# A change to a kernel

A Trainium2 kernel in Tile for eight cores. Each change is traced through the code before it is run; then its result is given, and at the end why.

## The inputs

From the reference program:

~~~python
D_MODEL = 1024
BATCH = 1
SEQ = 1024
DEPTH = 1
HEAD_DIM = 64
N_Q_HEADS = 8
N_KV_HEADS = 2
GROUP = N_Q_HEADS // N_KV_HEADS
WINDOW = 128
BLOCK = 128
ATTN_WIDTH = N_Q_HEADS * HEAD_DIM
KV_WIDTH = N_KV_HEADS * HEAD_DIM
CONV_WIDTH_CH = 512
CONV_TAPS = 3
MIX_WIDTH = ATTN_WIDTH + CONV_WIDTH_CH
IN_WIDTH = ATTN_WIDTH + 2 * KV_WIDTH + 3 * CONV_WIDTH_CH
D_FF = 2816
EPS = 1e-6
NEG_INF = -1e30
kernel_name = "hybrid_swa_sink_shortconv_convffn"
_drawn_inputs = setup_float32
def setup_float32(seed: int = 0) -> dict:
    key = jax.random.key(0)
    ks = jax.random.split(key, 16)
    f = jnp.float32
    L = DEPTH
    def gain(k, n):
        return jnp.ones((L, n), f) + 0.05 * jax.random.normal(k, (L, n), f)
    return {
        "x": jax.random.normal(ks[0], (BATCH, SEQ, D_MODEL), f),
        "attn_norm_w": gain(ks[1], D_MODEL),
        "w_in": jax.random.normal(ks[2], (L, D_MODEL, IN_WIDTH), f) * D_MODEL ** -0.5,
        "q_norm_w": gain(ks[3], HEAD_DIM),
        "k_norm_w": gain(ks[4], HEAD_DIM),
        "sinks": 0.5 * jax.random.normal(ks[5], (L, N_Q_HEADS), f),
        "conv_mix_w": jax.random.normal(ks[6], (L, CONV_TAPS, CONV_WIDTH_CH), f) * CONV_TAPS ** -0.5,
        "attn_out_norm_w": gain(ks[7], ATTN_WIDTH),
        "conv_out_norm_w": gain(ks[8], CONV_WIDTH_CH),
        "w_out": jax.random.normal(ks[9], (L, MIX_WIDTH, D_MODEL), f) * MIX_WIDTH ** -0.5,
        "ffn_norm_w": gain(ks[10], D_MODEL),
        "w_up": jax.random.normal(ks[11], (L, D_MODEL, 2 * D_FF), f) * D_MODEL ** -0.5,
        "ffn_conv_w": jax.random.normal(ks[12], (L, CONV_TAPS, 2 * D_FF), f) * CONV_TAPS ** -0.5,
        "w_down": jax.random.normal(ks[13], (L, D_FF, D_MODEL), f) * D_FF ** -0.5,
    }
def setup_float32(seed=0):
    import zlib
    import numpy as np
    out = dict(_drawn_inputs(seed))
    spreads = {}
    factors = {'sinks': 8.0}
    for name, (base, spread) in spreads.items():
        noise = np.random.default_rng([zlib.crc32(name.encode()), seed]).standard_normal(out[name].shape)
        drawn = base * np.exp(spread * noise) if base else spread * noise
        out[name] = __import__('jax').numpy.asarray(drawn.astype(out[name].dtype))
    for name, factor in factors.items():
        out[name] = (out[name] * factor).astype(out[name].dtype)
    return out
def setup_inputs():
    return {k: jnp.asarray(v).astype(jnp.bfloat16) for k, v in setup_float32(0).items()}
~~~

## The kernel

This version passes the check below.

~~~python
import numpy as np
import ml_dtypes
from concourse import bass, mybir
from concourse.libnrt import (
    PhysicalAddress,
    get_dma_mask_from_physical,
    logical_to_physical_core_id,
)
BF = mybir.dt.bfloat16
F32 = mybir.dt.float32
ALU = mybir.AluOpType
ACTF = mybir.ActivationFunctionType
AX = mybir.AxisListType
ET = mybir.EngineType
EPS = 1e-6
NEG = -1e30
def input_shard_spec():
    hb = "hbm"
    return {
        "sinks": (None, hb),
        "conv_mix_w": (None, None, hb),
        "attn_out_norm_w": (None, hb),
        "conv_out_norm_w": (None, hb),
        "w_down": (None, hb, None),
    }
C_MASK0, C_MASK1, C_COL = 128, 384, 640
def _tables():
    q = np.arange(128)[:, None]
    k = np.arange(256)[None, :]
    rel = q + 128 - k
    band = (rel >= 0) & (rel < 128)
    tab = np.zeros((4, 128, 642), np.float32)
    tab[:, :, 0:128] = np.eye(128)
    for s in range(4):
        tab[s, :, C_MASK0:C_MASK1] = np.where(band & ((k >= 128) | (s > 0)), 0.0, NEG)
        tab[s, :, C_MASK1:C_COL] = np.where(band, 0.0, NEG)
        tab[s, :, C_COL] = s > 0
    return tab.astype(ml_dtypes.bfloat16)
def _peer(arm, rank):
    base = arm.logical - arm.logical % 8
    phys = logical_to_physical_core_id(base + rank, 0, trn_type="TRN2")
    pa = PhysicalAddress.from_phys(phys)
    return pa, get_dma_mask_from_physical(arm.pa.phys, phys)
def kernel(tc, ins, outs):
    nc = tc.nc
    out = outs[0][0]
    x_d = ins["x"][0]
    win_d = ins["w_in"][0].rearrange("(kt p) f -> p kt f", p=128)
    wup_d = ins["w_up"][0].rearrange("(kt p) f -> p kt f", p=128)
    wdn_d = ins["w_down"][0].rearrange("(j p) f -> p j f", p=128)
    wout_d = ins["w_out"][0]
    tab_d = nc.inline_tensor(_tables(), name="const_tab")
    def rank_vals(eng):
        pid = eng.partition_id()
        h = pid % 2
        s = pid // 2
        return h, s
    sp_h, sp_s = rank_vals(nc.sync)
    gp_h, gp_s = rank_vals(nc.gpsimd)
    dv_h, dv_s = rank_vals(nc.vector)
    ac_h, ac_s = rank_vals(nc.scalar)
    from contextlib import ExitStack
    with ExitStack() as es:
        sb = es.enter_context(tc.sbuf_pool(name="sb", bufs=1))
        wk = es.enter_context(tc.sbuf_pool(name="wk", bufs=2))
        jk = es.enter_context(tc.sbuf_pool(name="jk", bufs=1))
        fw = es.enter_context(tc.sbuf_pool(name="fw", bufs=3))
        pbig = es.enter_context(tc.psum_pool(name="pbig", bufs=2))
        pone = es.enter_context(tc.psum_pool(name="pone", bufs=4))
        T = lambda shape, dt, name: sb.tile(shape, dt, name=name)
        ssr = [T([128, 8, 2], F32, f"ssr{t}") for t in range(2)]
        pr = [T([128, 1024], BF, f"pr{t}") for t in range(2)]
        hal = T([128, 8, 16], BF, "hal")
        dr = [T([128, 512], BF, f"dr{t}") for t in range(2)]
        gath = [T([128, 8, 512], BF, f"gath{t}") for t in range(2)]
        ctab = T([128, 642], BF, "ctab")
        ident = ctab[:, 0:128]
        mask = [ctab[:, C_MASK0:C_MASK1], ctab[:, C_MASK1:C_COL]]
        valid_t = T([128, 1], F32, "valid_t")
        ones = T([128, 1], BF, "ones")
        sinkb = T([128, 4], F32, "sinkb")
        prm = T([94, 128], BF, "prm")
        gA = T([128, 94], F32, "gA")
        gB = gA[:, 18:94]
        gqk = T([128, 1], F32, "gqk")
        x = [T([128, 1024], BF, f"x{t}") for t in range(3)]
        def load(eng, out_, in_):
            return eng.dma_start(out=out_, in_=in_)
        load(nc.scalar, ctab[:], tab_d[bass.ds(ac_s, 1), :, :].rearrange("a p f -> (a p) f"))
        load(nc.sync, x[1][:], x_d[bass.ds(sp_s * 256 + 128, 128), :])
        load(nc.scalar, x[0][:], x_d[bass.ds(ac_s * 256, 128), :])
        for i, nm in ((0, "attn_norm_w"), (8, "ffn_norm_w")):
            load(nc.gpsimd, prm[i : i + 8, :], ins[nm][0].rearrange("(k p) -> k p", p=128))
        for i, nm in ((16, "q_norm_w"), (17, "k_norm_w")):
            load(nc.gpsimd, prm[i : i + 1, :].rearrange("o (r d) -> o r d", r=2), ins[nm][0:1, :].unsqueeze(1).to_broadcast([1, 2, 64]))
        load(nc.gpsimd, prm[18:20, :], ins["attn_out_norm_w"][0].rearrange("(k p) -> k p", p=128))
        load(nc.gpsimd, prm[20:22, :], ins["conv_out_norm_w"][0].rearrange("(k p) -> k p", p=128))
        load(nc.gpsimd, prm[22:28, :], ins["conv_mix_w"][0].rearrange("t (k p) -> (t k) p", p=128))
        load(nc.gpsimd, sinkb[:], ins["sinks"][0].partition_broadcast(128))
        for a in range(2):
            for t3 in range(3):
                r0 = 28 + a * 33 + t3 * 11
                load(
                    nc.gpsimd,
                    prm[r0 : r0 + 11, :],
                    ins["ffn_conv_w"][0, t3, bass.ds(gp_h * 1408 + a * 2816, 1408)].rearrange("(j p) -> j p", p=128),
                )
        nc.gpsimd.memset(ones[:], 1.0)
        nc.vector.tensor_copy(valid_t[:], ctab[:, C_COL : C_COL + 1])
        valid = valid_t[:]
        wqkv = T([128, 8, 384], BF, "wqkv")
        wcv = T([128, 8, 768], BF, "wcv")
        wo = T([128, 4, 1024], BF, "wo")
        wup = [T([128, 8, 1408], BF, f"wup{a}") for a in range(2)]
        wdn = T([128, 11, 1024], BF, "wdn")
        nc.sync.dma_start(out=wqkv[:, :, 256:320], in_=win_d[:, :, bass.ds(sp_h * 64 + 512, 64)])
        nc.sync.dma_start(out=wqkv[:, :, 320:384], in_=win_d[:, :, bass.ds(sp_h * 64 + 640, 64)])
        nc.sync.dma_start(out=wqkv[:, :, 0:256], in_=win_d[:, :, bass.ds(sp_h * 256, 256)])
        nc.sync.dma_start(
            out=x[2][:],
            in_=x_d[bass.ds(((sp_s * 2 + 7) % 8) * 128, 128), :],
        )
        for i, c0 in enumerate((1280, 1792, 768)):
            nc.sync.dma_start(out=wcv[:, :, i * 256 : i * 256 + 256], in_=win_d[:, :, bass.ds(sp_h * 256 + c0, 256)])
        for i in range(2):
            nc.sync.dma_start(
                out=wo[:, i * 2 : i * 2 + 2, :],
                in_=wout_d[bass.ds(sp_h * 256 + i * 512, 256), :].rearrange("(k p) f -> p k f", p=128),
            )
        paced = []
        def paced_load(out_, in_):
            d = nc.sync.dma_start(out=out_, in_=in_)
            if len(paced) >= 3:
                tc.add_manual_dep(
                    d.ins,
                    paced[-3].ins.name,
                    mybir.DependencyInfo(mybir.DependencyClass.Sync, mybir.DependencyReason.DATA),
                    reason="bounded load backlog",
                )
            paced.append(d)
        for j0 in range(0, 11, 2):
            nj = min(2, 11 - j0)
            for a in range(2):
                paced_load(
                    wup[a][:, :, j0 * 128 : (j0 + nj) * 128],
                    wup_d[:, :, bass.ds(sp_h * 1408 + (a * 2816 + j0 * 128), nj * 128)],
                )
        for q in range(2):
            c0 = (1 - sp_h) * 512 if q == 0 else sp_h * 512
            for j0 in range(0, 11, 4):
                nj = min(4, 11 - j0)
                paced_load(wdn[:, j0 : j0 + nj, q * 512 : q * 512 + 512], wdn_d[:, j0 : j0 + nj, bass.ds(c0, 512)])
        pA = pone.tile([128, 94], BF, name="pA", tag="one")
        nc.tensor.transpose(pA[:], prm[:], ident[0:94, 0:94])
        nc.vector.tensor_copy(gA[:], pA[:])
        nc.vector.tensor_tensor(gqk[:], gA[:, 16:17], gA[:, 17:18], ALU.mult)
        hT = T([128, 8, 384], BF, "hT")
        kbd = T([128, 2, 384], BF, "kbd")
        vv = T([128, 3, 64], BF, "vv")
        nc.gpsimd.memset(kbd[:], 0.0)
        h2T = T([128, 8, 258], BF, "h2T")
        eps = T([128, 1], F32, "eps")
        nc.gpsimd.memset(eps[:], EPS)
        mhalf = T([128, 1], F32, "mhalf")
        nc.gpsimd.memset(mhalf[:], -0.5)
        def rsqrt_act(dst, src, scale):
            nc.scalar.activation(dst, src, ACTF.Ln, scale=scale, bias=eps[:])
            nc.scalar.activation(dst, dst, ACTF.Exp, scale=-0.5)
        def rsqrt_pool(dst, src, scale):
            nc.vector.tensor_scalar(dst, src, scale, EPS, ALU.mult, ALU.add)
            nc.gpsimd.tensor_tensor(dst, dst, mhalf[:], ALU.pow)
        def rows_to_T(xt, ss, rsqrt, gain, dstT, tok0, extra=None):
            r = wk.tile([128, 1], F32, name="r")
            rsqrt(r[:], ss[:], 1.0 / 1024)
            dg = wk.tile([128, 128], BF, name="dg")
            nc.vector.tensor_scalar(dg[:], ident, r[:], None, ALU.mult)
            if extra is not None:
                dg2 = wk.tile([128, 128], BF, name="dg2")
                nc.vector.tensor_scalar(dg2[:], dg[:], extra, None, ALU.mult)
                dg = dg2
            ps = pbig.tile([128, 8, 128], F32, name="psT", tag="big")
            for k in range(8):
                nc.tensor.matmul(ps[:, k, :], lhsT=xt[:, k * 128 : k * 128 + 128], rhs=dg[:], start=True, stop=True)
            nc.vector.tensor_tensor(
                dstT[:, 0:4, tok0 : tok0 + 128],
                ps[:, 0:4, :],
                gain[:, 0:4].unsqueeze(2).to_broadcast([128, 4, 128]),
                ALU.mult,
            )
            for k in range(4, 8):
                nc.scalar.activation(dstT[:, k, tok0 : tok0 + 128], ps[:, k, :], ACTF.Copy, scale=gain[:, k : k + 1])
        def stage_x(t):
            junk = jk.tile([128, 1024], BF, name="junk")
            ss = wk.tile([128, 1], F32, name="ss")
            nc.scalar.activation(junk[:], x[t][:], ACTF.Square, accum_out=ss[:])
            tok0 = (t + 1) * 128 if t < 2 else 0
            rows_to_T(x[t], ss, rsqrt_act, gA[:, 0:8], hT, tok0, extra=valid if t == 2 else None)
        qTs = [T([128, 2, 128], BF, f"qT{t}") for t in range(2)]
        def stage_qkv(t):
            blk = t + 1 if t < 2 else 0
            tok0 = blk * 128
            c0 = 0 if t < 2 else 256
            ps = pone.tile([128, 384], F32, name="psq", tag="one")
            for k in range(8):
                nc.tensor.matmul(
                    ps[:, c0:384], lhsT=hT[:, k, tok0 : tok0 + 128], rhs=wqkv[:, k, c0:384], start=(k == 0), stop=(k == 7)
                )
            nh = 5 if t < 2 else 1
            f0 = 0 if t < 2 else 256
            sq = wk.tile([128, 5, 64], F32, name="sq")
            nc.scalar.activation(sq[:, 0:nh, :], ps[:, f0:320].rearrange("p (a d) -> p a d", d=64), ACTF.Square)
            nc.scalar.activation(vv[:, blk, :], ps[:, 320:384], ACTF.Copy)
            s5 = wk.tile([128, 5], F32, name="s5")
            nc.vector.tensor_reduce(s5[:, 0:nh], sq[:, 0:nh, :], AX.X, ALU.add)
            r5 = wk.tile([128, 5], F32, name="r5")
            rsqrt_act(r5[:, 0:nh], s5[:, 0:nh], 1.0 / 64)
            qk = wk.tile([128, 6, 64], BF, name="qk")
            a0 = 0 if t < 2 else 4
            nc.vector.tensor_tensor(
                qk[:, a0:5, :],
                ps[:, f0:320].rearrange("p (a d) -> p a d", d=64),
                r5[:, 0:nh].unsqueeze(2).to_broadcast([128, nh, 64]),
                ALU.mult,
            )
            nc.scalar.activation(qk[:, 5, :], ps[:, 256:320], ACTF.Copy, scale=r5[:, nh - 1 : nh])
            pt = pone.tile([128, 3, 128], BF, name="pt", tag="one")
            for i in range(0 if t < 2 else 2, 3):
                nc.tensor.transpose(pt[:, i, :], qk[:, 2 * i : 2 * i + 2, :].rearrange("p a d -> p (a d)"), ident)
            for i in range(2):
                pp = slice(i * 64, i * 64 + 64)
                nc.vector.tensor_scalar(kbd[pp, i, tok0 : tok0 + 128], pt[pp, 2, :], gqk[pp, :], None, ALU.mult)
            if t < 2:
                nc.scalar.activation(qTs[t][:], pt[:, 0:2, :], ACTF.Copy)
        aT = [T([128, 2, 128], BF, f"aT{t}") for t in range(2)]
        ssl = [T([128, 2], F32, f"ssl{t}") for t in range(2)]
        def stage_att(t):
            k0 = t * 128
            S = pbig.tile([128, 4, 256], F32, name="S", tag="big")
            m4 = wk.tile([128, 4], F32, name="m4")
            nm = wk.tile([128, 4], F32, name="nm")
            l4 = wk.tile([128, 4], F32, name="l4")
            P = wk.tile([128, 4, 256], BF, name="P")
            for hp in range(2):
                hs = slice(2 * hp, 2 * hp + 2)
                nc.tensor.matmul(S[:, hs, :], lhsT=qTs[t][:, hp, :], rhs=kbd[:, :, k0 : k0 + 256], start=True, stop=False)
                nc.tensor.matmul(
                    S[:, hs, :], lhsT=ident, rhs=mask[t].unsqueeze(1).to_broadcast([128, 2, 256]), start=False, stop=True
                )
                nc.vector.tensor_reduce(m4[:, hs], S[:, hs, :], AX.X, ALU.max)
                nc.vector.scalar_tensor_tensor(nm[:, hs], m4[:, hs], -0.125, nsink[:, hs], ALU.mult, ALU.min)
                for hd in (2 * hp, 2 * hp + 1):
                    nc.scalar.activation(
                        P[:, hd, :], S[:, hd, :], ACTF.Exp, bias=nm[:, hd : hd + 1], scale=0.125, accum_out=l4[:, hd : hd + 1]
                    )
            e4 = wk.tile([128, 4], F32, name="e4")
            nc.vector.tensor_tensor(e4[:], sinkb[:], nm[:], ALU.add)
            nc.scalar.activation(e4[:], e4[:], ACTF.Exp)
            nc.vector.tensor_tensor(l4[:], l4[:], e4[:], ALU.add)
            rl = wk.tile([128, 4], F32, name="rl")
            nc.vector.reciprocal(rl[:], l4[:])
            pP = pone.tile([128, 4, 2, 128], BF, name="pP", tag="one")
            PT = wk.tile([128, 4, 2, 128], BF, name="PT")
            for hp in range(2):
                hs = slice(2 * hp, 2 * hp + 2)
                for hd in (2 * hp, 2 * hp + 1):
                    for j in range(2):
                        nc.tensor.transpose(pP[:, hd, j, :], P[:, hd, j * 128 : j * 128 + 128], ident)
            nc.vector.tensor_copy(PT[:, 0:2], pP[:, 0:2])
            nc.scalar.activation(PT[:, 2:4], pP[:, 2:4], ACTF.Copy)
            O = pone.tile([128, 4, 64], F32, name="O", tag="one")
            for hd in range(4):
                for j in range(2):
                    nc.tensor.matmul(O[:, hd, :], lhsT=PT[:, hd, j, :], rhs=vv[:, t + j, :], start=(j == 0), stop=(j == 1))
            a = wk.tile([128, 4, 64], BF, name="a")
            nc.vector.tensor_tensor(a[:], O[:], rl[:].unsqueeze(2).to_broadcast([128, 4, 64]), ALU.mult)
            junk = jk.tile([128, 256], BF, name="junk")
            nc.scalar.activation(
                junk[:], a[:].rearrange("p a d -> p (a d)"), ACTF.Square, accum_out=ssl[t][:, 0:1]
            )
            pa = pone.tile([128, 2, 128], BF, name="pa", tag="one")
            for i in range(2):
                nc.tensor.transpose(pa[:, i, :], a[:, 2 * i : 2 * i + 2, :].rearrange("p a d -> p (a d)"), ident)
            for i in range(2):
                nc.scalar.activation(aT[t][:, i, :], pa[:, i, :], ACTF.Copy, scale=gB[:, i : i + 1])
        cw = [T([128, 2, 128], BF, f"cw{t}") for t in range(2)]
        def stage_conv(t):
            tok0 = 128 + t * 128
            sqc = wk.tile([128, 2, 128], BF, name="sqc")
            for ct in range(2):
                ps = pone.tile([128, 3, 130], F32, name="psc", tag="one")
                for i in range(3):
                    lo = 2 if i == 2 else 0
                    for k in range(8):
                        nc.tensor.matmul(
                            ps[:, i, lo:130],
                            lhsT=wcv[:, k, i * 256 + ct * 128 : i * 256 + ct * 128 + 128],
                            rhs=hT[:, k, tok0 - 2 + lo : tok0 + 128],
                            start=(k == 0),
                            stop=(k == 7),
                        )
                z = wk.tile([128, 130], F32, name="z")
                zc = wk.tile([128, 130], F32, name="zc")
                nc.scalar.activation(zc[:], ps[:, 0, :], ACTF.Copy)
                nc.vector.tensor_tensor(z[:], zc[:], ps[:, 1, :], ALU.mult)
                y = wk.tile([128, 128], F32, name="y")
                w = lambda tap: gB[:, 4 + tap * 2 + ct : 5 + tap * 2 + ct]
                nc.scalar.activation(y[:], z[:, 2:130], ACTF.Copy, scale=w(2))
                nc.vector.scalar_tensor_tensor(y[:], z[:, 1:129], w(1), y[:], ALU.mult, ALU.add)
                nc.vector.scalar_tensor_tensor(y[:], z[:, 0:128], w(0), y[:], ALU.mult, ALU.add)
                c = wk.tile([128, 128], F32, name="c")
                nc.vector.tensor_tensor(c[:], y[:], ps[:, 2, 2:130], ALU.mult)
                nc.scalar.activation(sqc[:, ct, :], c[:], ACTF.Square)
                nc.scalar.activation(cw[t][:, ct, :], c[:], ACTF.Copy, scale=gB[:, 2 + ct : 3 + ct])
            psn = pone.tile([128, 1], F32, name="psn", tag="one")
            for ct in range(2):
                nc.tensor.matmul(psn[:], lhsT=sqc[:, ct, :], rhs=ones[:], start=(ct == 0), stop=(ct == 1))
            nc.vector.tensor_copy(ssl[t][:, 1:2], psn[:])
        Pb = [T([128, 1024], BF, f"Pb{t}") for t in range(2)]
        x1 = [T([128, 1024], BF, f"x1{t}") for t in range(2)]
        rr = [T([128, 2], F32, f"rr{t}") for t in range(2)]
        act = T([128, 11, 256], BF, "act")
        dsend = [T([128, 512], BF, f"dsend{t}") for t in range(2)]
        xr = [T([128, 512], F32, f"xr{t}") for t in range(2)]
        hsend = T([128, 8, 2], BF, "hsend")
        nsink = T([128, 4], F32, "nsink")
        nc.vector.tensor_scalar(nsink[:], sinkb[:], -1.0, None, ALU.mult)
        shared = [b[:] for b in (*ssr, *pr, hal, *dr, *gath)]
        cc = es.enter_context(tc.collective(replica_groups=[list(range(8))], shared_outs=shared, sems=10))
        (s_ss1, s_ss0, s_p1, s_p0, s_hal, s_d0, s_d1, s_f0, s_f1, s_f2) = cc.sems
        s_ss, s_p, s_d, s_f = (s_ss0, s_ss1), (s_p0, s_p1), (s_d0, s_d1), (s_f1, s_f0, s_f2)
        def to_pair(dst, src, sem):
            for arm in tc.SwitchCoreId([ET.Pool], n=128):
                pa, mask_ = _peer(arm, arm.logical % 8 ^ 1)
                cc.remote_dma(dst[:], src[:], remote_sem=sem, pid=pa.pnc, routing_id=pa.rid, dma_engine_mask=mask_)
            cc.wait_inc(sem, 16, acquire=[dst[:]])
        def to_all(dst, src, sem):
            n = cc.remote_dma_broadcast_einops(dst, src, remote_sem=sem, repeat="R p f -> S p R f")
            cc.wait_inc(sem, n, acquire=[dst])
        def stage_ss(t):
            to_all(ssr[t][:], ssl[t][:], s_ss[t])
            pair = [ssr[t][:, bass.ds(dv_s * 2 + i, 1), :].rearrange("p o f -> p (o f)") for i in range(2)]
            nc.vector.tensor_tensor(rr[t][:], pair[0], pair[1], ALU.add)
            rsqrt_act(rr[t][:], rr[t][:], 1.0 / 512)
        def stage_wout(t):
            psC = pbig.tile([128, 1024], F32, name="psC", tag="big")
            psA = pbig.tile([128, 1024], F32, name="psA", tag="big")
            for ps, lhs, w0 in ((psC, cw[t], 2), (psA, aT[t], 0)):
                for n in range(2):
                    for i in range(2):
                        nc.tensor.matmul(
                            ps[:, n * 512 : n * 512 + 512],
                            lhsT=lhs[:, i, :],
                            rhs=wo[:, w0 + i, n * 512 : n * 512 + 512],
                            start=(i == 0),
                            stop=(i == 1),
                        )
            for n in range(2):
                ns = slice(n * 512, n * 512 + 512)
                tmp = wk.tile([128, 512], F32, name="tmp")
                nc.scalar.activation(tmp[:], psC[:, ns], ACTF.Copy, scale=rr[t][:, 1:2])
                nc.vector.scalar_tensor_tensor(Pb[t][:, ns], psA[:, ns], rr[t][:, 0:1], tmp[:], ALU.mult, ALU.add)
        def stage_x1(t):
            to_pair(pr[t], Pb[t], s_p[t])
            nc.vector.tensor_tensor(x[t][:], x[t][:], Pb[t][:], ALU.add)
            ss2 = wk.tile([128, 2], F32, name="ss2")
            for n in range(2):
                ns = slice(n * 512, n * 512 + 512)
                nc.vector.tensor_tensor(x1[t][:, ns], x[t][:, ns], pr[t][:, ns], ALU.add)
                junk = jk.tile([128, 512], BF, name="junk")
                nc.scalar.activation(junk[:], x1[t][:, ns], ACTF.Square, accum_out=ss2[:, n : n + 1])
            ss = wk.tile([128, 1], F32, name="sss")
            nc.vector.tensor_tensor(ss[:], ss2[:, 0:1], ss2[:, 1:2], ALU.add)
            rows_to_T(x1[t], ss, rsqrt_pool, gA[:, 8:16], h2T, 2 + t * 128)
        def stage_halo():
            nc.vector.tensor_copy(hsend[:], h2T[:, :, 256:258])
            to_all(hal[:], hsend[:].rearrange("p a b -> p (a b)"), s_hal)
            nc.vector.tensor_scalar(
                h2T[:, :, 0:2],
                hal[:, bass.ds((dv_s * 2 + dv_h + 6) % 8, 1), :].rearrange("p o (a b) -> p (o a) b", b=2),
                valid,
                None,
                ALU.mult,
            )
        def gw(a, tap, j):
            c = 10 + a * 33 + tap * 11 + j
            return gB[:, c : c + 1]
        def stage_up(t):
            c0, n = (130, 128) if t == 1 else (0, 132)
            o0, m = (130, 126) if t == 1 else (0, 130)
            for j in range(11):
                ps = pone.tile([128, 2, 132], F32, name="psu", tag="one")
                for a in range(2):
                    for k in range(8):
                        nc.tensor.matmul(
                            ps[:, a, 0:n],
                            lhsT=wup[a][:, k, j * 128 : j * 128 + 128],
                            rhs=h2T[:, k, c0 : c0 + n],
                            start=(k == 0),
                            stop=(k == 7),
                        )
                tg = fw.tile([128, 2, 130], F32, name="tg")
                for a in range(2):
                    nc.scalar.activation(tg[:, a, 0:m], ps[:, a, 2 : 2 + m], ACTF.Copy, scale=gw(a, 2, j))
                    for tap in (1, 0):
                        nc.vector.scalar_tensor_tensor(
                            tg[:, a, 0:m], ps[:, a, tap : tap + m], gw(a, tap, j), tg[:, a, 0:m], ALU.mult, ALU.add
                        )
                sg = fw.tile([128, 130], F32, name="sg")
                nc.scalar.activation(sg[:, 0:m], tg[:, 0, 0:m], ACTF.Silu)
                eng = nc.vector if t == 1 else nc.gpsimd
                eng.tensor_tensor(act[:, j, o0 : o0 + m], sg[:, 0:m], tg[:, 1, 0:m], ALU.mult)
        def down_mm(ps, t, c0, n):
            for j in range(11):
                nc.tensor.matmul(
                    ps, lhsT=act[:, j, t * 128 : t * 128 + 128], rhs=wdn[:, j, c0 : c0 + n], start=(j == 0), stop=(j == 10)
                )
        def stage_down():
            for t in (1, 0):
                psP = pone.tile([128, 512], F32, name="psP", tag="one")
                down_mm(psP[:], t, 0, 512)
                nc.scalar.activation(dsend[t][:], psP[:], ACTF.Copy)
                to_pair(dr[t], dsend[t], s_d[t])
                nc.vector.tensor_tensor(xr[t][:], x1[t][:, bass.ds(dv_h * 512, 512)], dr[t][:], ALU.add)
            for t, c0, n in chunks:
                psO = pone.tile([128, 512], F32, name="psO", tag="one")
                down_mm(psO[:, 0:n], t, 512 + c0, n)
                nc.vector.tensor_tensor(gath[t][:, 0, c0 : c0 + n], psO[:, 0:n], xr[t][:, c0 : c0 + n], ALU.add)
            for arm in tc.SwitchCoreId([ET.Pool], n=128):
                me = arm.logical % 8
                if me:
                    pa, mask_ = _peer(arm, 0)
                    for i, (t, c0, n) in enumerate(chunks):
                        cc.remote_dma(
                            gath[t][:, me, c0 : c0 + n],
                            gath[t][:, 0, c0 : c0 + n],
                            remote_sem=s_f[i],
                            pid=pa.pnc,
                            routing_id=pa.rid,
                            dma_engine_mask=mask_,
                        )
                else:
                    for i, (t, c0, n) in enumerate(chunks):
                        inc = 0
                        for r in range(1, 8):
                            src = logical_to_physical_core_id(arm.logical + r, 0, trn_type="TRN2")
                            inc += bin(get_dma_mask_from_physical(src, arm.pa.phys)).count("1")
                        cc.wait_inc(s_f[i], inc, acquire=[gath[t][:, :, c0 : c0 + n]])
            ov = out.rearrange("(s t p) (hh c) -> t p s hh c", s=4, t=2, hh=2)
            for arm in tc.SwitchCoreId([ET.SP], n=128):
                if arm.logical % 8 == 0:
                    for t, c0, n in chunks:
                        for hh in range(2):
                            nc.sync.dma_start(
                                out=ov[t, :, :, hh, c0 : c0 + n],
                                in_=gath[t][:].rearrange("p (s h) c -> p s h c", h=2)[:, :, hh, c0 : c0 + n],
                            )
        chunks = ((1, 0, 512), (0, 0, 256), (0, 256, 256))
        stage_x(1)
        stage_x(0)
        stage_qkv(1)
        stage_qkv(0)
        stage_att(1)
        stage_conv(1)
        stage_x(2)
        stage_qkv(2)
        stage_ss(1)
        stage_wout(1)
        stage_att(0)
        stage_conv(0)
        stage_x1(1)
        stage_ss(0)
        stage_wout(0)
        stage_halo()
        stage_up(1)
        stage_x1(0)
        stage_up(0)
        stage_down()
~~~

## The check

Each version is built for the chip and then run in the instruction-level simulator with its race detector on. The run must end, and the outputs must be finite and agree with the reference within bounds. A version can fail by a data race, a semaphore race, a deadlock, NaN or inf, wrong values, a read of memory that it has not written, or a refusal by the build. The simulator fills memory that was never written with NaN and refuses most reads of bytes that still belong to an earlier tile. Tile gives a tile its slot at its first write; tiles of one tag take their slots in the order in which the code first writes them, while other ready work may be reordered; a deadlock over slots is found when the kernel is built.

## Change 1, to the kernel above

~~~diff
--- before.py
+++ after.py
@@ -79,32 +79,36 @@
         valid_t = T([128, 1], F32, "valid_t")
         ones = T([128, 1], BF, "ones")
         sinkb = T([128, 4], F32, "sinkb")
-        prm = T([94, 128], BF, "prm")
-        gA = T([128, 94], F32, "gA")
-        gB = gA[:, 18:94]
+        prmA = T([10, 128], BF, "prmA")
+        prmB = T([84, 128], BF, "prmB")
+        gA = T([128, 10], F32, "gA")
+        gB = T([128, 84], F32, "gB")
         gqk = T([128, 1], F32, "gqk")
         x = [T([128, 1024], BF, f"x{t}") for t in range(3)]
         def load(eng, out_, in_):
             return eng.dma_start(out=out_, in_=in_)
+        nc.scalar.preload_act_table_set("natural_log_exp_and_others")
         load(nc.scalar, ctab[:], tab_d[bass.ds(ac_s, 1), :, :].rearrange("a p f -> (a p) f"))
         load(nc.sync, x[1][:], x_d[bass.ds(sp_s * 256 + 128, 128), :])
         load(nc.scalar, x[0][:], x_d[bass.ds(ac_s * 256, 128), :])
-        for i, nm in ((0, "attn_norm_w"), (8, "ffn_norm_w")):
-            load(nc.gpsimd, prm[i : i + 8, :], ins[nm][0].rearrange("(k p) -> k p", p=128))
-        for i, nm in ((16, "q_norm_w"), (17, "k_norm_w")):
-            load(nc.gpsimd, prm[i : i + 1, :].rearrange("o (r d) -> o r d", r=2), ins[nm][0:1, :].unsqueeze(1).to_broadcast([1, 2, 64]))
-        load(nc.gpsimd, prm[18:20, :], ins["attn_out_norm_w"][0].rearrange("(k p) -> k p", p=128))
-        load(nc.gpsimd, prm[20:22, :], ins["conv_out_norm_w"][0].rearrange("(k p) -> k p", p=128))
-        load(nc.gpsimd, prm[22:28, :], ins["conv_mix_w"][0].rearrange("t (k p) -> (t k) p", p=128))
+        load(nc.gpsimd, prmA[0:8, :], ins["attn_norm_w"][0].rearrange("(k p) -> k p", p=128))
+        for i, nm in ((8, "q_norm_w"), (9, "k_norm_w")):
+            load(
+                nc.gpsimd,
+                prmA[i : i + 1, :].rearrange("o (r d) -> o r d", r=2),
+                ins[nm][0:1, :].unsqueeze(1).to_broadcast([1, 2, 64]),
+            )
+        load(nc.gpsimd, prmB[0:2, :], ins["attn_out_norm_w"][0].rearrange("(k p) -> k p", p=128))
+        load(nc.gpsimd, prmB[2:4, :], ins["conv_out_norm_w"][0].rearrange("(k p) -> k p", p=128))
+        load(nc.gpsimd, prmB[4:10, :], ins["conv_mix_w"][0].rearrange("t (k p) -> (t k) p", p=128))
         load(nc.gpsimd, sinkb[:], ins["sinks"][0].partition_broadcast(128))
         for a in range(2):
-            for t3 in range(3):
-                r0 = 28 + a * 33 + t3 * 11
-                load(
-                    nc.gpsimd,
-                    prm[r0 : r0 + 11, :],
-                    ins["ffn_conv_w"][0, t3, bass.ds(gp_h * 1408 + a * 2816, 1408)].rearrange("(j p) -> j p", p=128),
-                )
+            load(
+                nc.gpsimd,
+                prmB[10 + a * 33 : 43 + a * 33, :].rearrange("(t j) p -> t j p", t=3),
+                ins["ffn_conv_w"][0, :, bass.ds(gp_h * 1408 + a * 2816, 1408)].rearrange("t (j p) -> t j p", p=128),
+            )
+        load(nc.gpsimd, prmB[76:84, :], ins["ffn_norm_w"][0].rearrange("(k p) -> k p", p=128))
         nc.gpsimd.memset(ones[:], 1.0)
         nc.vector.tensor_copy(valid_t[:], ctab[:, C_COL : C_COL + 1])
         valid = valid_t[:]
@@ -113,20 +117,6 @@
         wo = T([128, 4, 1024], BF, "wo")
         wup = [T([128, 8, 1408], BF, f"wup{a}") for a in range(2)]
         wdn = T([128, 11, 1024], BF, "wdn")
-        nc.sync.dma_start(out=wqkv[:, :, 256:320], in_=win_d[:, :, bass.ds(sp_h * 64 + 512, 64)])
-        nc.sync.dma_start(out=wqkv[:, :, 320:384], in_=win_d[:, :, bass.ds(sp_h * 64 + 640, 64)])
-        nc.sync.dma_start(out=wqkv[:, :, 0:256], in_=win_d[:, :, bass.ds(sp_h * 256, 256)])
-        nc.sync.dma_start(
-            out=x[2][:],
-            in_=x_d[bass.ds(((sp_s * 2 + 7) % 8) * 128, 128), :],
-        )
-        for i, c0 in enumerate((1280, 1792, 768)):
-            nc.sync.dma_start(out=wcv[:, :, i * 256 : i * 256 + 256], in_=win_d[:, :, bass.ds(sp_h * 256 + c0, 256)])
-        for i in range(2):
-            nc.sync.dma_start(
-                out=wo[:, i * 2 : i * 2 + 2, :],
-                in_=wout_d[bass.ds(sp_h * 256 + i * 512, 256), :].rearrange("(k p) f -> p k f", p=128),
-            )
         paced = []
         def paced_load(out_, in_):
             d = nc.sync.dma_start(out=out_, in_=in_)
@@ -138,6 +128,20 @@
                     reason="bounded load backlog",
                 )
             paced.append(d)
+        paced_load(wqkv[:, :, 256:320], win_d[:, :, bass.ds(sp_h * 64 + 512, 64)])
+        paced_load(wqkv[:, :, 320:384], win_d[:, :, bass.ds(sp_h * 64 + 640, 64)])
+        paced_load(wqkv[:, :, 0:256], win_d[:, :, bass.ds(sp_h * 256, 256)])
+        paced_load(
+            x[2][:],
+            x_d[bass.ds(((sp_s * 2 + 7) % 8) * 128, 128), :],
+        )
+        for i, c0 in enumerate((1280, 1792, 768)):
+            paced_load(wcv[:, :, i * 256 : i * 256 + 256], win_d[:, :, bass.ds(sp_h * 256 + c0, 256)])
+        for i in range(2):
+            paced_load(
+                wo[:, i * 2 : i * 2 + 2, :],
+                wout_d[bass.ds(sp_h * 256 + i * 512, 256), :].rearrange("(k p) f -> p k f", p=128),
+            )
         for j0 in range(0, 11, 2):
             nj = min(2, 11 - j0)
             for a in range(2):
@@ -150,10 +154,10 @@
             for j0 in range(0, 11, 4):
                 nj = min(4, 11 - j0)
                 paced_load(wdn[:, j0 : j0 + nj, q * 512 : q * 512 + 512], wdn_d[:, j0 : j0 + nj, bass.ds(c0, 512)])
-        pA = pone.tile([128, 94], BF, name="pA", tag="one")
-        nc.tensor.transpose(pA[:], prm[:], ident[0:94, 0:94])
+        pA = pone.tile([128, 10], BF, name="pA", tag="one")
+        nc.tensor.transpose(pA[:], prmA[:], ident[0:10, 0:10])
         nc.vector.tensor_copy(gA[:], pA[:])
-        nc.vector.tensor_tensor(gqk[:], gA[:, 16:17], gA[:, 17:18], ALU.mult)
+        nc.vector.tensor_tensor(gqk[:], gA[:, 8:9], gA[:, 9:10], ALU.mult)
         hT = T([128, 8, 384], BF, "hT")
         kbd = T([128, 2, 384], BF, "kbd")
         vv = T([128, 3, 64], BF, "vv")
@@ -370,7 +374,7 @@
                 nc.scalar.activation(junk[:], x1[t][:, ns], ACTF.Square, accum_out=ss2[:, n : n + 1])
             ss = wk.tile([128, 1], F32, name="sss")
             nc.vector.tensor_tensor(ss[:], ss2[:, 0:1], ss2[:, 1:2], ALU.add)
-            rows_to_T(x1[t], ss, rsqrt_pool, gA[:, 8:16], h2T, 2 + t * 128)
+            rows_to_T(x1[t], ss, rsqrt_pool, gB[:, 76:84], h2T, 2 + t * 128)
         def stage_halo():
             nc.vector.tensor_copy(hsend[:], h2T[:, :, 256:258])
             to_all(hal[:], hsend[:].rearrange("p a b -> p (a b)"), s_hal)
@@ -459,6 +463,9 @@
         stage_x(0)
         stage_qkv(1)
         stage_qkv(0)
+        pB = pone.tile([128, 84], BF, name="pB", tag="one")
+        nc.tensor.transpose(pB[:], prmB[:], ident[0:84, 0:84])
+        nc.vector.tensor_copy(gB[:], pB[:])
         stage_att(1)
         stage_conv(1)
         stage_x(2)
@@ -471,6 +478,7 @@
         stage_ss(0)
         stage_wout(0)
         stage_halo()
+        nc.scalar.preload_act_table_set("silu_and_others")
         stage_up(1)
         stage_x1(0)
         stage_up(0)
~~~

### Trace

1. The diff, in order:
- `prm` [94,128] becomes `prmA` [10,128] and `prmB` [84,128]. `gA` shrinks to 10 columns, and `gB` becomes its own F32 tile of 84 columns instead of a view of `gA`.
- `preload_act_table_set("natural_log_exp_and_others")` is added on ScalarE before its loads.
- The gpsimd parameter loads take new row numbers. The six `ffn_conv_w` loads become two with a three-dim destination, and `ffn_norm_w` moves to `prmB[76:84]`.
- The `wqkv`, `x[2]`, `wcv` and `wo` loads move below `paced_load` and go through it.
- `pA` is [128,10], and `gqk` reads columns 8 and 9.
- `stage_x1` reads its gain from `gB[:, 76:84]`.
- `pB` (tag "one") with a transpose and a copy is added between `stage_qkv(0)` and `stage_att(1)`.
- `preload_act_table_set("silu_and_others")` is added before `stage_up(1)`.

2. Are all rows of `prmA` written and read at the right columns? `prmA[0:8, :]` takes `attn_norm_w`, whose 1024 values make 8 rows of 128. Rows 8 and 9 take `q_norm_w` and `k_norm_w`, each as 2 copies of 64. The transpose makes column c of `gA` from row c. `stage_x` uses `gA[:, 0:8]`, and `gqk` multiplies `gA[:, 8:9]` by `gA[:, 9:10]`. All ten rows are covered and the meanings are kept.

3. The same for `prmB`. Rows 0:2 hold attn_out (256 values per core), 2:4 conv_out, and 4:10 conv_mix (3 taps by 2). The ffn loads cover `10 + a * 33 : 43 + a * 33`, that is 10:43 for a=0 and 43:76 for a=1. Rows 76:84 hold ffn_norm. The union is 0:84 with no gap.
- Readers: `gB[:, i : i + 1]` uses 0..1, `gB[:, 2 + ct : 3 + ct]` uses 2..3, and `w(tap)` uses 4+2·tap+ct, so 4..9.
- `gw` uses 10+33a+11·tap+j. Its first is 10, a middle one (a=0, tap 2, j=5) is 37, and its last (a=1, tap 2, j=10) is 75.
- Old `gB` began at column 18 of `gA`, where attn_out sat, so these offsets did not change.

4. Does the merged ffn load give row 10+33a+11t+j the values of tap t, block j? The source `ins["ffn_conv_w"][0, :, bass.ds(gp_h * 1408 + a * 2816, 1408)]` split as `t j p` has steps 5632, 128 and 1 with counts 3, 11 and 128. Its largest start is 1408+2816=4224, ending at 5632, which is in bounds. The destination `.rearrange("(t j) p -> t j p", t=3)` names partition base+11t+j. In index order, t=0 covers rows 10..20, t=1 21..31 and t=2 32..42. These are the rows that the old loop wrote with `r0 = 28 + a * 33 + t3 * 11`, less 18.

5. Is that destination legal? Its second dim steps one whole partition. The Trainium skill's DMA page warns that an SBUF-side DMA pattern whose non-leading dim steps whole partitions builds and runs but mis-addresses, because the partition comes from dim 0 alone. Taken literally with dims [11 rows, 3], [1 row, 11], [1, 128], only rows 10, 21, 32, 43, 54 and 65 would be addressed as partitions, and the rest of each run would land further along in the same partition. Rows such as 11 would stay unwritten, and the `prmB` transpose would read NaN.

6. Does the pattern have to reach the DMA in that form? The two outer steps nest exactly: 3 blocks of 11 rows at a pitch of 11 rows are one dim of 33 rows stepping one row. The pattern is therefore equal, element for element, to `prmB[10:43, :]` with dim 0 = [row, 33]. The page's example `(k p) f -> p k f` does not fold that way. Whether the builder folds the two dims, or the simulator walks them flat, is not in the printed lines. This stays open as the main risk.

7. Element counts of that load: the destination has 3·11·128 = 4224 per a, and the source 3·1408 = 4224. Dtypes are both bf16, so there is no cast. The runs are 256 bytes.

8. Paced loads. `if len(paced) >= 3` makes load n wait for load n-3. The list now begins with 9 moved loads (3 of wqkv, x[2], 3 of wcv, 2 of wo), then 12 wup and 6 wdn, 27 in all. Load 3 (`x[2]`) waits for load 0, load 13 for load 10, and load 26 for load 23. Each edge points backwards on the same queue, and the producer is a DMA that waits for nothing later, so no cycle forms. Each destination slice is written once. Could a slice be missed? The three wqkv column ranges 256:320, 320:384 and 0:256 cover 0:384; wcv covers 0:768; wo covers 0:4. Addresses match the removed lines. Closed.

9. `pA` and `pB`. Both are bf16 transposes of bf16 operands with even widths, 10 and 84. The PSUM page says that 1- or 2-byte transposes write two slots at a time as one word, and that an odd count or a stepped output harms neighbours. Widths here are even and the outputs contiguous, so each element lands at its own address. The identities `ident[0:10, 0:10]` and `ident[0:84, 0:84]` match contraction lengths 10 and 84, all starting at partition 0.

10. Slots of tag "one", four of them. The first writes run `pA`, `psq`(1), `pt`(1), `psq`(0), `pt`(0), `pB`, then the tiles of `stage_att(1)`. `pB` is the sixth tile and takes the slot of a finished one. It is freed by `nc.vector.tensor_copy(gB[:], pB[:])`, which needs only `prmB` and `ident`. The gpsimd loads behind `prmB` wait on nothing in PSUM, so there is no slot cycle. 84 bf16 values are 168 bytes, inside one bank.

11. Is any `gB` read traced before its write? The functions are defined earlier but called later. `stage_x` and `stage_qkv` use only `gA` and `gqk`. The first `gB` read is in `stage_att(1)`, called after the copy. `gain` as `gB[:, 76:84]` gives `gain[:, 0:4]` and `gain[:, k : k + 1]`, in bounds for k up to 7. The copy is VectorE from PSUM to F32 SBUF, a legal pair.

12. ScalarE preloads. The first names a set that the Trainium skill lists as holding exp and ln, which is what `rsqrt_act` needs. The second sits after `stage_ss(0)`, the last Ln/Exp user in code order; later ScalarE work is Silu, Copy and Square. If the scheduler moved a preload, would an Exp run on a wrong set? The compiler back end puts a load before every activation that needs one, by the ScalarE page. The skill does not list a set called "silu_and_others", so its name rests on the builder.

13. Space grows by about 256 bytes per partition. The large tiles sum to about 160 KB, and the rotating pools add some 31 KB, well under 208 KiB.

14. Weighing. Columns, bounds, slots and waits all close. The riskiest new access is the ffn load with split destination partitions. The line that supports it is `prmB[10 + a * 33 : 43 + a * 33, :]`, a contiguous 33-row range whose split folds back to a single partition dim. If it does not fold, rows 11 and onward stay unwritten and the transpose of `prmB` meets unwritten memory. The forecast leans towards a pass, with that read as the runner-up.

Verdict before the run: it passes the check (chance of passing: 60 in 100).

### Result

The version read memory that it had not written, or went out of bounds.

~~~text
concourse.bass_interp.WorkerFailure: Worker process crashed during simulation: 1 (exit code 1), 2 (exit code 1), 3 (exit code 1), 4 (exit code 1), 5 (exit code 1), 6 (exit code 1), 7 (exit code 1), 8 (exit code 1)
Worker 1 raised ValueError: prmB_134: access pattern [[1408, 3], [1, 1408]] at element offset 1280, with 2-byte elements, spans bytes [0, 2816) of each partition, counted from the tensor's first byte there, but the tensor's bytes there are [0, 256). On trn2 a run past the end does not wrap into the next partition: it lands on whatever is allocated after the tensor in the same one. Keep the access inside the tensor, or allocate one tensor that covers the whole range
(The other workers' errors are in this exception's `raised`, and on stderr.)
~~~

## Trying a fix

Step 5 found this fault. Offset 1280 is row 10 of `prmB` at 128 elements, and `[[1408, 3], [1, 1408]]` is its run past the row: 1408 elements, 2816 bytes, against 256. One load per tap keeps each destination's rows in one leading dim.

~~~diff
--- before.py
+++ after.py
@@ -104,9 +104,11 @@
         load(nc.gpsimd, sinkb[:], ins["sinks"][0].partition_broadcast(128))
         for a in range(2):
-            load(
-                nc.gpsimd,
-                prmB[10 + a * 33 : 43 + a * 33, :].rearrange("(t j) p -> t j p", t=3),
-                ins["ffn_conv_w"][0, :, bass.ds(gp_h * 1408 + a * 2816, 1408)].rearrange("t (j p) -> t j p", p=128),
-            )
+            for t3 in range(3):
+                r0 = 10 + a * 33 + t3 * 11
+                load(
+                    nc.gpsimd,
+                    prmB[r0 : r0 + 11, :],
+                    ins["ffn_conv_w"][0, t3, bass.ds(gp_h * 1408 + a * 2816, 1408)].rearrange("(j p) -> j p", p=128),
+                )
         load(nc.gpsimd, prmB[76:84, :], ins["ffn_norm_w"][0].rearrange("(k p) -> k p", p=128))
         nc.gpsimd.memset(ones[:], 1.0)
~~~

Each of six loads now writes 11 rows of 128 elements, the form that passed before the change; starts 10, 21, 32, 43, 54 and 65 cover rows 10 to 75 once, and row 76 begins `ffn_norm_w`. No space is added. The patch adds four DMAs, back to the old count of six. What remains is a fault that the crash hid, in the activation table preloads, the paced loads or `pB`. That risk is moderate. Chance of passing: 87 in 100.

The patched version passed the check.

The run confirms that six loads of 11 rows pass with the preloads, the paced loads and the `pB` transpose in place; it was not made on a chip, and no run tested those hunks alone. The patch cures the fault. It gives up one part of the change, the merging of six `ffn_conv_w` loads into two, and adds no order. No other printed load splits SBUF rows over two dims.

## Why change 1 failed

The deciding rule is in the message and on the Trainium skill's DMA page: a DMA takes the SBUF partition from dim 0 only, and later steps stay inside that partition's row. Before the change each `ffn_conv_w` load wrote `prm[r0 : r0 + 11, :]`, whose dim 0 is the rows, one row apart.

A chip would be harmed too (not run): the page records such patterns building, running and writing unrelated SBUF bytes. Each addressed partition would receive 2560 bytes past its row, and most of rows 10 to 75 would stay unwritten.

The trace in hindsight. Step 6 went wrong. Step 5 had cited the right warning, and step 6 set it aside with "The two outer steps nest exactly: 3 blocks of 11 rows at a pitch of 11 rows are one dim of 33 rows". The inner dims nest just as exactly, 11 rows at a pitch of 128 elements and 128 elements at step 1, and the message shows that these two were merged while `t` stayed as dim 0. No printed line of the code shows which dims the builder folds, and without any fold the rule already condemns `t j p`, since `j` is a later dim that steps whole partitions. The claim that `(k p) f -> p k f` differs by not folding was no exemption; the page grants none of that kind.

Step 5's list of addressed rows agrees with the message's outer step. Step 7's runs of 256 bytes hold only for the view as intended. Step 14 repeats step 6's fold as the line of support and counts the bounds as closed, which the message refutes. Its "rows 11 and onward stay unwritten" is too wide: rows 21, 32, 43, 54 and 65 are addressed, and rows 76 to 83 have their own load. Unwritten memory is in any case a later effect; the out-of-bounds access is refused first.

The patched version passed with the fold left out and the rest of the change kept, in line with the closing of the columns in steps 2 and 3 and of the waits and slots in steps 8 to 11.

To carry over. When several SBUF parameter DMAs are merged into one by splitting the partition range into two dims, check that every dim after the first of the SBUF side steps inside a partition; that the view equals a contiguous row range is no defence.
